# A change to a kernel

A Trainium2 kernel in raw Bass. Each change is traced through the code before it is run; then its result is given, and at the end why.

## The inputs

From the reference program:

~~~python
D_MODEL = 1024
BATCH = 1
SEQ = 256
DEPTH = 2
N_META = 16
CONV_GROUPS = 8
CONV_GROUP_DIM = 64
D_CONV = CONV_GROUPS * CONV_GROUP_DIM
CONV_WIDTH = 3
MLA_HEADS = 8
QK_NOPE = 64
QK_ROPE = 32
V_HEAD = 64
Q_LORA = 256
KV_LORA = 128
D_MLA = MLA_HEADS * V_HEAD
ROPE_BASE = 10000.0
Q_BLOCK = 128
NEG_INF = -1e30
D_FF = 2816
N_BRANCH = 2
ALPHA = (2 * DEPTH) ** 0.25
BETA = (8 * DEPTH) ** -0.25
LN_EPS = 1e-5
RMS_EPS = 1e-6
IN_SPLITS = (D_CONV, D_CONV, D_CONV, Q_LORA, KV_LORA, QK_ROPE, D_MODEL, D_MODEL)
D_IN = sum(IN_SPLITS)
CHUNK = 64
N_BRANCH_2 = 3
POOL_GROUPS = 4
POOL_GW = 128
POOL_W = POOL_GROUPS * POOL_GW
POOL_WINDOWS = (2, 4, 8, 16)
ML_HEADS = 4
ML_DH = 128
ML_W = ML_HEADS * ML_DH
CONV_W = 4
FOX_HEADS = 8
FOX_DH = 64
FOX_W = FOX_HEADS * FOX_DH
N_EXPERTS = 8
TOP_K = 2
D_FF_EXPERT = 3584
MOE_BLOCK = 128
NORM_EPS = 1e-6
IN_SIZES = (POOL_W, ML_W, ML_W, ML_W, ML_W, ML_HEADS, ML_HEADS, FOX_W, FOX_W, FOX_W, FOX_HEADS, N_BRANCH_2 * D_MODEL)
def setup_inputs(seed=0):
    out = dict(first_inputs(seed))
    for name, value in second_inputs(seed + 1).items():
        if name != "x":
            out[name + "_2"] = value
    return out
def setup_inputs(seed=0):
    import zlib
    import numpy as np
    out = dict(_drawn_inputs(seed))
    spreads = {}
    factors = {'mix_b_gate': 8.0,
     'q_norm_g': 8.0,
     'kv_norm_g': 6.786,
     'ml_b_i_2': 64.0,
     'moe_b_router_2': 3.671}
    for name, (base, spread) in spreads.items():
        noise = np.random.default_rng([zlib.crc32(name.encode()), seed]).standard_normal(out[name].shape)
        drawn = base * np.exp(spread * noise) if base else spread * noise
        out[name] = __import__('jax').numpy.asarray(drawn.astype(out[name].dtype))
    for name, factor in factors.items():
        out[name] = (out[name] * factor).astype(out[name].dtype)
    return out
~~~

## The kernel

This version passes the check below. Parts that the changes do not touch are left out, as marked.

~~~python
from contextlib import ExitStack
import numpy as np
import concourse.bass as bass
from concourse import mybir
F32 = mybir.dt.float32
F16 = mybir.dt.float16
U32 = mybir.dt.uint32
I32 = mybir.dt.int32
ALU = mybir.AluOpType
ACT = mybir.ActivationFunctionType
AX = mybir.AxisListType
P = 128
D = 1024
# ... lines 14 to 16 left out
T1 = SEQ + META
T2 = SEQ
DEPTH = 2
FF = 2816
FC = FF // P
FFE = 3584
EC = FFE // P
EXPERTS = 8
HEADS1 = 8
NOPE, ROPE, VH = 64, 32, 64
# ... lines 27 to 37 left out
DOWN_COLS = 256
DOWN_BLOCKS = D // DOWN_COLS
DOWN_GROUPS = 4
class Phase:
    def __init__(self, first, units, size, base, after, gates):
        self.first, self.units, self.size, self.base, self.after, self.gates = first, units, size, base, after, gates
def schedule(rows, first, vec, act, gates, behind):
# ... lines 45 to 47 left out
    for name, units, size, who, outputs, up in rows:
        out[name] = Phase(first + at, units, size, vec if who == "vec" else act, sizes[at + units:at + units + 2], gates)
# ... lines 50 to 52 left out
        gates += outputs if up else 0
    return out, first + at, vec, act, gates
ROWS1 = [
    ("up1", FC, UNIT, "vec", FC, True),
    ("down1", 2 * KC, FC // 2 * P, "vec", KC, False),
# ... lines 58 to 63 left out
    ("up2", FC, UNIT, "vec", FC, True),
    ("down2", 2 * KC, FC // 2 * P, "vec", KC, False),
# ... lines 66 to 75 left out
DENSE2 = [("up", FC, UNIT, "vec", FC, True), ("down", 2 * KC, FC // 2 * P, "vec", KC, False)]
EXPERT2 = [("up", EC, UNIT, "vec", EC, True), ("down", DOWN_BLOCKS * DOWN_GROUPS, EC // DOWN_GROUPS * DOWN_COLS, "vec", 0, False)]
S1, L_UNITS, L_VEC, L_ACT, L_GATES = schedule(ROWS1, 0, 0, 0, 0, [UNIT, UNIT])
# ... lines 79 to 85 left out
V_END0 = S21["branch"].base
# ... lines 87 to 96 left out
def over_units(eng, phase, quads, body, loop=True):
# ... lines 98 to 106 left out
def over_units_ahead(eng, phase, quads, split, take, loop=True):
# ... lines 108 to 126 left out
def allocate(nc, ctx):
    k = Core()
    def sb(name, shape, dt):
        return ctx.enter_context(nc.sbuf_tensor(name, shape, dt))
# ... lines 131 to 139 left out
    ff = sb("ff", [P, EC * T2], F32)
    k.a_hi1 = ff[:, 0:FC * T1 // 2].bitcast(F16).rearrange("p (c t) -> p c t", t=T1)
    k.a_lo1 = ff[:, FC * T1 // 2:FC * T1].bitcast(F16).rearrange("p (c t) -> p c t", t=T1)
    k.a_hi2 = ff[:, 0:EC * T2 // 2].bitcast(F16).rearrange("p (c t) -> p c t", t=T2)
    k.a_lo2 = ff[:, EC * T2 // 2:EC * T2].bitcast(F16).rearrange("p (c t) -> p c t", t=T2)
    k.a_hi3 = ff[:, 0:EC * P // 2].bitcast(F16).rearrange("p (c t) -> p c t", t=P)
    k.a_lo3 = ff[:, EC * P // 2:EC * P].bitcast(F16).rearrange("p (c t) -> p c t", t=P)
# ... lines 147 to 162 left out
    k.d_hi = mix[:, 4 * D:4 * D + DOWN_COLS // 2].bitcast(F16)
    k.d_lo = mix[:, 4 * D + DOWN_COLS // 2:4 * D + DOWN_COLS].bitcast(F16)
    at = 4 * D + DOWN_COLS
# ... lines 166 to 180 left out
    k.pt = ff[:, at:at + 2 * 432].rearrange("p (b t) -> p b t", t=432)
    at += 2 * 432
    k.gm = ff[:, at:at + 2 * T2].rearrange("p (b t) -> p b t", t=T2)
    k.stat = sb("stat", [P, 2, 8], F32)
    k.std = k.sq[:, 6:8, :]
    k.rstd = sb("rstd", [P, 2, T1], F32)
    k.gp = sb("gp", [P, 2, 16], F32)
    k.gx = sb("gx", [P, 2, 16], F32)
    k.ge = sb("ge", [P, 2, 16], F32)
    k.gl = sb("gl", [P, 2, 16], F32)
    k.lf = sb("lf", [P, 2, 12], F32)
    k.cum = sb("cum", [P, 2, 12], F32)
    k.gbias = sb("gbias", [P, DEPTH, 16], F32)
    k.wr = sb("wr", [P, KC, EXPERTS], F32)
    k.rb = sb("rb", [P, EXPERTS], F32)
    k.lg = sb("lg", [P, 2, EXPERTS], F32)
    k.top = sb("top", [P, 2, 8], F32)
    k.topi = sb("topi", [P, 2, 8], U32)
    k.topf = sb("topf", [P, 2, 8], F32)
    k.rt = sb("rt", [P, 2, 8], F32)
    k.ga = sb("ga", [P, 2, EXPERTS], F32)
    k.gb = sb("gb", [P, 2, EXPERTS], F32)
    k.gates = sb("gates", [P, 2, EXPERTS], F32)
# ... lines 204 to 209 stand in the diff
    k.slot_col = sb("slot_col", [P, 1], F32)
    k.ms = sb("ms", [P, 2, 4], F32)
    k.rows = sb("rows", [N1, P], F32)
    k.col = sb("col", [P, N1], F32)
    k.rows2 = sb("rows2", [N2, DEPTH, P], F32)
    k.col2 = sb("col2", [P, DEPTH, N2], F32)
    k.pscale = sb("pscale", [P, DEPTH, 4], F32)
    k.ident = sb("ident", [P, P], F32)
    k.tri = sb("tri", [P, P], F32)
    k.ntri = sb("ntri", [P, 2 * P], F32)
    k.mask = sb("mask", [P, 3 * P], F32)
    k.mean_w = sb("mean_w", [P, P], F32)
    k.ones = sb("ones", [P, P], F32)
    k.cos = sb("cos", [P, T1], F32)
    k.sin = sb("sin", [P, T1], F32)
    k.rot = sb("rot", [P, ROPE], F32)
    k.place = sb("place", [ROPE, 2, QK], F32)
    k.icnt = sb("icnt", [P, 4, 16], F32)
    k.eidx = sb("eidx", [P, EXPERTS], F32)
    k.eps = sb("eps", [P, 3], F32)
    k.ps = ctx.enter_context(nc.psum_tensor("ps", [P, 8, 512], F32))
    k.loaded = [sem(f"loaded{j}") for j in range(SLOTS)]
    k.fox_loaded = [sem(f"fox_loaded{j}") for j in range(SLOTS)]
# ... lines 233 to 235 left out
    k.vec_evac = sem("vec_evac")
    k.act_evac = sem("act_evac")
    k.silu_ready = sem("silu_ready")
    k.ff_ready = sem("ff_ready")
# ... lines 240 to 307 left out
    k.down_hi_ready = sem("down_hi_ready")
# ... lines 309 to 327 left out
def sp_program(sp, k, i, out):
# ... lines 329 to 336 left out
    def chunks(w, c0, c, n0, n):
        return w[c0 * P:(c0 + c) * P, :][:, bass.ds(n0, n)].rearrange("(c p) n -> p c n", p=P)
    def up(phase, q, w_gate, w_up, gate0, up0):
        def unit(trip, j, g, q):
            u = (trip * SLOTS + j) * P
            slot(g, q, (KC, P), chunks(w_gate, 0, KC, u + gate0, P), (KC, P), chunks(w_up, 0, KC, u + up0, P))
        over_units(sp, phase, q, unit)
    def down(phase, q, w, fc):
        half, part = fc // 2, fc // 4
        cut = [(0, part), (part, half - part)]
        def unit(trip, j, g, q):
            m = (trip * 2 + j // 2) * P
            at = (j % 2) * half
            (a0, an), (b0, bn) = cut
            slot(g, q, (an, P), chunks(w, at + a0, an, m, P), (bn, P), chunks(w, at + b0, bn, m, P))
        over_units(sp, phase, q, unit)
    def wide(phase, q, w, col):
        def unit(trip, j, g, q):
            c = col(trip, j)
            slot(g, q, (KC // 2, 256), chunks(w, 0, KC // 2, c, 256), (KC // 2, 256), chunks(w, KC // 2, KC // 2, c, 256))
# ... lines 357 to 359 left out
    with sp.Fori(0, DEPTH) as l:
        q = l * (L_UNITS // SLOTS)
        up(S1["up1"], q, i["ffn1_w_up"][l], i["ffn1_w_up"][l], 0, FF)
        down(S1["down1"], q, i["ffn1_w_down"][l], FC)
# ... lines 364 to 366 left out
        for u in range(16):
            c0 = u * 256 if u < 8 else 1952 + (u - 8) * 256
            slot(win.first + u % SLOTS, q + u // SLOTS, (KC // 2, 256), chunks(w_in, 0, KC // 2, c0, 256),
                 (KC // 2, 256), chunks(w_in, KC // 2, KC // 2, c0, 256))
        for u in range(2):
            n = 4 * QK
            slot(S1["uq"].first + u, q, (1, n), chunks(i["w_uq"][l], 0, 1, u * n, n), (1, n), chunks(i["w_uq"][l], 1, 1, u * n, n))
# ... lines 374 to 376 left out
        def branch(trip, j, g, q):
            m = (trip * SLOTS + j) * P
            slot(g, q, (4, P), chunks(i["w_br_conv"][l], 0, 4, m, P), (4, P), chunks(i["w_br_mla"][l], 0, 4, m, P))
        over_units(sp, S1["branch"], q, branch)
        wide(S1["wo"], q, i["w_o"][l], over)
        up(S1["up2"], q, i["ffn2_w_up"][l], i["ffn2_w_up"][l], 0, FF)
        down(S1["down2"], q, i["ffn2_w_down"][l], FC)
    for l in range(DEPTH):
# ... lines 385 to 388 left out
        slot(g, 0, (KC, 8), chunks(w_in, 0, KC, 2560, 8), (KC, 8), chunks(w_in, 0, KC, 4104, 8))
# ... lines 390 to 395 left out
        def branch2(trip, j, g, q):
            m = (trip * SLOTS + j) * P
            slot(g, q, (4, P), chunks(i["w_br_pool_2"][l], 0, 4, m, P), (4, P), chunks(i["w_br_ml_2"][l], 0, 4, m, P))
            dst = k.w32[:, g % SLOTS, 8 * P:12 * P].rearrange("p (c n) -> p c n", n=P)
            sp.dma_start(dst, chunks(i["w_br_fox_2"][l], 0, 4, m, P)).then_inc(k.fox_loaded[g % SLOTS], 16)
        over_units(sp, s["branch"], 0, branch2)
        wide(s["wout"], 0, i["w_out_2"][l], lambda t, j: (t * SLOTS + j) * 256)
        if l == 0:
            up(s["up"], 0, i["ff_w_gate_2"][0], i["ff_w_up_2"][0], 0, 0)
            down(s["down"], 0, i["ff_w_down_2"][0], FC)
    def moe_round(r):
        with sp.Fori(0, EXPERTS) as e:
            q = (e + r * EXPERTS) * (E_UNITS // SLOTS)
            up(SE["up"], q, i["moe_w_gate_2"][0][e], i["moe_w_up_2"][0][e], 0, 0)
            w = i["moe_w_down_2"][0][e]
            n = EC // DOWN_GROUPS
            def unit(trip, j, g, q):
                c, col = n * j, trip * DOWN_COLS
                slot(g, q, (n // 2, DOWN_COLS), chunks(w, c, n // 2, col, DOWN_COLS),
                     (n - n // 2, DOWN_COLS), chunks(w, c + n // 2, n - n // 2, col, DOWN_COLS))
            over_units(sp, SE["down"], q, unit)
# ... lines 417 to 421 left out
def act_program(act, k, i, out):
    def split(g, q, size):
# ... lines 424 to 430 left out
        act.activation(k.w_hi[:, s, 0:size], k.w32[:, s, 0:size], ACT.Copy, scale=WS).then_inc(k.hi_ready, 1)
    def unit_used(g, q):
        act.wait_ge(k.unit_done, q * SLOTS + (g + 1 + SLOTS))
    def up(phase, q, vec0, gates0, t):
        def take(trip, j, g, q):
            o = trip * SLOTS + j
            unit_used(g, q)
            act.wait_ge(k.vec_evac, vec0 + o + (phase.base + 1))
            act.activation(k.silu[:, j % 2, 0:t], k.ps[:, 2 * (j % 2), 0:t], ACT.Silu, scale=UNW).then_inc(k.silu_ready, 1)
# ... lines 440 to 442 left out
    def layer_norm(n):
# ... lines 444 to 448 left out
        act.activation(k.x_hi[:, :, :], k.h[:, :, :], ACT.Copy).then_inc(k.x_hi_ready, 1)
    def rms_norm(n, to_parts=True):
# ... lines 451 to 453 left out
        if to_parts:
            act.wait_ge(k.h_ready, 3 * DEPTH + n + 1)
            act.activation(k.x_hi[:, :, 0:T2], k.sq[:, :, 0:T2], ACT.Copy).then_inc(k.x_hi_ready, 1)
    def heads(items0, heads0, blocks, heads, exp, last_rows):
        nb = len(blocks)
        items = heads * nb
        def copy(h):
# ... lines 461 to 463 left out
            if last_rows:
                act.activation(k.pt[:, h % 2, 0:416], k.ps[:, 6 + h % 2, 0:416], ACT.Copy)
                act.activation(k.pt[0:last_rows, h % 2, 416:432], k.ps[0:last_rows, 6 + h % 2, 416:432], ACT.Copy).then_inc(k.pt_ready, 1)
            else:
                act.activation(k.pt[:, h % 2, 0:384], k.ps[:, 6 + h % 2, 0:384], ACT.Copy).then_inc(k.pt_ready, 1)
# ... lines 469 to 506 left out
    for c in range(KC):
        act.wait_ge(k.turned, c + 1)
        act.activation(k.h[:, c, :], k.ps[:, 4 + c % 4, 0:T1], ACT.Copy).then_inc(k.turned_out, 1)
    act.drain()
    act.activation(k.x_hi[:, :, :], k.h[:, :, :], ACT.Copy).then_inc(k.x_hi_ready, 1)
    act.wait_ge(k.cols2_turned, 1)
    for l in range(DEPTH):
        cp = act.activation(k.col2[:, l, :], k.ps[:, 6, l * N2:(l + 1) * N2], ACT.Copy)
# ... lines 515 to 517 left out
    with act.Fori(0, DEPTH) as l:
        q, vec0, act0, gates0 = l * (L_UNITS // SLOTS), l * L_VEC, l * L_ACT, l * L_GATES
# ... lines 520 to 527 left out
        up(S1["up1"], q, vec0, gates0 + S1["up1"].gates, T1)
        ahead_only(S1["down1"], q)
        act.wait_ge(k.vec_turned, l + 2)
        act.activation(k.col[:, :], k.ps[:, 6, 0:N1], ACT.Copy).then_inc(k.vec_ready, 1)
        act.drain()
        layer_norm(l * 3)
        def take_win(u, g, q):
            unit_used(g, q)
            b = 2 * (u % 2)
            if u < 8:
                act.activation(k.mix1[:, 2 * u:2 * u + 2, :], k.ps[:, b:b + 2, 0:T1], ACT.Copy, scale=UNW).then_inc(k.act_evac, 1)
            else:
                for c in range(2):
                    n = 2 * (u - 8) + c
                    a = act.activation(k.mix1[:, 16 + n, :], k.ps[:, b + c, 0:T1], ACT.Sigmoid, scale=UNW,
# ... lines 543 to 552 left out
        act.activation(k.std[:, 0, :], k.ps[:, 4, 0:T1], ACT.Sqrt, bias=k.eps[:, 1:2], scale=float(D) / 256)
        act.activation(k.std[:, 1, :], k.ps[:, 5, 0:T1], ACT.Sqrt, bias=k.eps[:, 1:2], scale=float(D) / 128).then_inc(k.lat_std, 1)
        act.wait_ge(k.lat_normed, l + 1)
        act.activation(k.y_hi[:, 2, 0:3, :], k.sq[:, 3:6, :], ACT.Copy).then_inc(k.lat_hi, 1)
# ... lines 557 to 559 left out
        for u, (name, n_out) in enumerate((("uq", 2), ("uq", 2), ("uk", 4), ("uv", 3))):
            g = S1["uq"].first + u
            split(g + AHEAD, q, later[u])
            for o in range(n_out):
# ... lines 564 to 569 left out
                if name == "uq":
                    h = 4 * u + 2 * o
                    a = act.activation(k.qf[0:QK, h:h + 2, :], k.ps[0:QK, b:b + 2, 0:T1], ACT.Copy, scale=UNW)
                elif name == "uk":
                    a = act.activation(k.kf[0:NOPE, 2 * o:2 * o + 2, :], k.ps[0:NOPE, b:b + 2, 0:T1], ACT.Copy, scale=UNW)
                else:
                    n = QB1[o][1]
                    a = act.activation(k.vt1[0:n, o, :], k.ps[0:n, b, :], ACT.Copy, scale=UNW)
                a.then_inc(k.act_evac, 1)
        heads(l * 24, l * 8, QB1, HEADS1, softmax_exp, META)
        for c in range(4):
            act.wait_ge(k.heads_summed, l * 8 + 2 * c + 2)
            act.activation(k.y_hi[:, 1, c, :], k.ps[:, c, 0:T1], ACT.Copy).then_inc(k.y_hi_ready, 1)
# ... lines 583 to 585 left out
        up(S1["up2"], q, vec0, gates0 + S1["up2"].gates, T1)
        ahead_only(S1["down2"], q)
        layer_norm(l * 3 + 2)
    for l in range(DEPTH):
# ... lines 590 to 592 left out
        else:
            act.wait_ge(k.vec_evac, V_LAYER1 + 2)
        rms_norm(2 * l)
        def take_values(trip, j, g, q):
            unit_used(g, q)
            b = 2 * (j % 2)
            act.activation(k.vtok[:, :, 256 * j:256 * j + 256], k.ps[:, b:b + 2, 0:256], ACT.Copy, scale=UNW).then_inc(k.act_evac, 1)
        over_units_ahead(act, s["values"], 0, split, take_values)
        def take_small(trip, j, g, q):
            unit_used(g, q)
            act.activation(k.gp[:, :, :], k.ps[:, 0:2, 0:16], ACT.Copy, scale=UNW).then_inc(k.act_evac, 1)
        over_units_ahead(act, s["small"], 0, split, take_small)
        def take_plain(trip, j, g, q):
# ... lines 606 to 608 left out
            act.activation(k.mix2[:, bass.ds(c, 2), :], k.ps[:, b:b + 2, 0:T2], ACT.Copy, scale=UNW).then_inc(k.act_evac, 1)
# ... lines 610 to 613 left out
        act.activation(k.gl[:, :, :], k.ge[:, :, :], ACT.Exp, scale=-1.0)
        act.drain()
        act.activation(k.ge[:, :, :], k.gl[:, :, :], ACT.Ln, bias=1.0).then_inc(k.gate_ln, 1)
        def take_gated(trip, j, g, q):
# ... lines 618 to 620 left out
            act.activation(k.mix2[:, bass.ds(c, 2), :], k.ps[:, b:b + 2, 0:T2], ACT.Sigmoid, scale=UNW).then_inc(k.act_evac, 1)
# ... lines 622 to 627 left out
        for o in range(2):
            for c in range(2):
                n = 2 * o + c
                a = act.activation(k.pa[:, n, 0:T2], k.ps[:, 2 * o + c, 0:T2], ACT.Copy, scale=k.pscale[:, l, n:n + 1])
# ... lines 632 to 635 left out
        act.wait_ge(k.heads_summed, h0 + ML_HEADS)
        act.activation(k.sq[:, 0:4, 0:T2], k.ps[:, 0:4, 0:T2], ACT.Square).then_inc(k.ml_squared, 1)
        act.wait_ge(k.ml_mean, l + 1)
        act.activation(k.sq[:, 4:8, 0:T2], k.ps[:, 4:6, :].rearrange("p b (h t) -> p (b h) t", t=T2), ACT.Sqrt, bias=k.eps[:, 1:2],
                       scale=float(D) / P).then_inc(k.ml_std, 1)
        act.wait_ge(k.ml_ready, l + 1)
        act.activation(k.y_hi[:, 1, :, 0:T2], k.sq[:, 0:4, 0:T2], ACT.Copy).then_inc(k.ml_hi, 1)
        heads(i0 + 8, h0 + ML_HEADS, QB2, FOX_HEADS, softmax_exp, 0)
        for c in range(4):
            act.wait_ge(k.heads_summed, h0 + ML_HEADS + 2 * c + 2)
            act.activation(k.y_hi[:, 2, c, 0:T2], k.ps[:, c, 0:T2], ACT.Copy).then_inc(k.y_hi_ready, 1)
        ahead_only(s["branch"], 0)
        ahead_only(s["wout"], 0)
        act.wait_ge(k.vec_evac, s["wout"].base + 4 + 2)
        rms_norm(2 * l + 1, to_parts=l == 0)
        if l == 0:
            up(s["up"], 0, 0, s["up"].gates, T2)
            ahead_only(s["down"], 0)
    act.dma_start(k.final_g, i["final_norm_g_2"].rearrange("(a n) -> a n", a=1).broadcast_to([P, D])).then_inc(k.final_g_loaded, 16)
    act.wait_ge(k.xt_turned, 1)
    act.activation(k.xt_hi[:, :, :], k.ps[:, 0:4, :].rearrange("p (b c) n -> p b (c n)", b=2), ACT.Copy).then_inc(k.xt_hi_ready, 1)
    act.wait_ge(k.lg_ready, 1)
    act.activation(k.rt[:, :, 1], k.rt[:, :, 0], ACT.Exp).then_inc(k.lg_exped, 1)
    def expert(r, e, sched):
        n = e + r * EXPERTS
# ... lines 661 to 671 stand in the diff
            expert(r, e, SE)
        expert(r, EXPERTS - 1, SE_LAST)
    moe_round(0)
    act.wait_ge(k.more_ready, 1)
    more = act.value_load(k.more[0:1, 0:1], min_val=0, max_val=1)
    with act.If(more > 0):
        q1 = EXPERTS * (E_UNITS // SLOTS)
        split(E_FIRST, q1, UNIT)
        split(E_FIRST + 1, q1, UNIT)
        moe_round(1)
    act.wait_ge(k.all_added, 1)
    y = k.ps[:, 4:8, :].rearrange("p (b c) n -> p b (c n)", b=2)
    for b in range(2):
        act.activation(k.squares[:, b, :], y[:, b, :], ACT.Square, accum_out=k.ms[:, b, 0:1])
    act.drain()
    act.activation(k.ms[:, :, 1], k.ms[:, :, 0], ACT.Sqrt, bias=k.eps[:, 1:2], scale=1.0 / D).then_inc(k.final_std, 1)
    for b in range(2):
        act.wait_ge(k.row_ready, b + 1)
        act.dma_start(out[0, b * P:(b + 1) * P, :], k.out_rows[:, b, :]).then_inc(k.stored, 16)
    act.wait_ge(k.stored, 32)
def vec_program(vec, k, i, out):
    def split(g, q, size):
        s = g % SLOTS
# ... lines 695 to 701 left out
    def up(phase, q, gates0, t, factor):
        def take(trip, j, g, q):
            o, b = trip * SLOTS + j, j % 2
            vec.wait_ge(k.silu_ready, gates0 + o + (phase.gates + 1))
            vec.wait_ge(k.ff_ready, gates0 + o + (phase.gates + 1))
            vec.scalar_tensor_tensor(k.prod[:, b, 0:t], k.silu[:, b, 0:t], factor * UNW, k.ps[:, 2 * b + 1, 0:t],
                                     ALU.mult, ALU.mult).then_inc(k.vec_evac, 1)
        over_units_ahead(vec, phase, q, split, take)
    def down(phase, q, add):
        def take(trip, j, g, q):
            if (j % 2) == 1:
                unit_used(g, q)
                add(trip * 2 + j // 2, k.ps[:, 2 * (j // 2), :])
        over_units_ahead(vec, phase, q, split, take)
    def add_scaled(m, acc):
        vec.scalar_tensor_tensor(k.h[:, bass.ds(m, 1), :], k.h[:, bass.ds(m, 1), :], WS * ALPHA, acc[:, 0:T1].unsqueeze(1),
                                 ALU.mult, ALU.add).then_inc(k.vec_evac, 1)
    def add_plain(m, acc):
        x = k.h[:, bass.ds(m, 1), META:T1]
        vec.scalar_tensor_tensor(x, acc[:, 0:T2].unsqueeze(1), UNW, x, ALU.mult, ALU.add).then_inc(k.vec_evac, 1)
# ... lines 722 to 777 left out
    vec.sem_inc(k.vec_evac, 2)
    vec.sem_inc(k.vec_turned, 1)
    vec.sem_inc(k.act_evac, 2)
    vec.sem_inc(k.ff_ready, 2)
# ... lines 782 to 788 left out
    with vec.Fori(0, DEPTH) as l:
        q, gates0 = l * (L_UNITS // SLOTS), l * L_GATES
        up(S1["up1"], q, gates0, T1, 0.5)
        down(S1["down1"], q, add_scaled)
# ... lines 793 to 815 left out
        vec.wait_ge(k.act_evac, l * L_ACT + (S1["uq"].base + 4 + 2))
# ... lines 817 to 829 left out
        def take_branch(trip, j, g, q):
            m, b = trip * SLOTS + j, 2 * (j % 2)
            unit_used(g, q)
            vec.scalar_tensor_tensor(k.tmp[:, 0:1, :], k.ps[:, b:b + 1, 0:T1], UNW, k.mix1[:, bass.ds(m + 16, 1), :], ALU.mult, ALU.mult)
            vec.scalar_tensor_tensor(k.tmp[:, 1:2, :], k.ps[:, b + 1:b + 2, 0:T1], UNW, k.mix1[:, bass.ds(m + 24, 1), :],
                                     ALU.mult, ALU.mult).then_inc(k.vec_evac, 1)
# ... lines 836 to 838 left out
            vec.tensor_copy(k.x_hi[:, bass.ds(m, 1), :], k.tmp[:, 2:3, :])
            vec.drain()
            vec.tensor_tensor(k.x_lo[:, bass.ds(m, 1), :], k.tmp[:, 2:3, :], k.x_hi[:, bass.ds(m, 1), :], ALU.subtract).then_inc(k.merged_ready, 1)
        over_units_ahead(vec, S1["branch"], q, split, take_branch)
        def take_wo(trip, j, g, q):
            c, b = (trip * SLOTS + j) * 2, 2 * (j % 2)
            unit_used(g, q)
            h = k.h[:, bass.ds(c, 2), :]
            vec.scalar_tensor_tensor(h, h, WS * ALPHA, k.ps[:, b:b + 2, 0:T1], ALU.mult, ALU.add).then_inc(k.vec_evac, 1)
# ... lines 848 to 850 left out
        up(S1["up2"], q, gates0, T1, 0.5)
        down(S1["down2"], q, add_scaled)
        vec.drain()
        layer_norm(l * 3 + 2, C1["ln_g"] + 2 * KC, C1["ln_b"] + 2 * KC)
    for l in range(DEPTH):
# ... lines 856 to 860 left out
        vec.wait_ge(k.act_evac, s["small"].base + 1 + 2)
# ... lines 862 to 908 left out
        vec.wait_ge(k.act_evac, s["group"].base + 2 + 2)
# ... lines 910 to 916 left out
        def take_branch2(trip, j, g, q):
            m, b = trip * SLOTS + j, 2 * (j % 2)
            unit_used(g, q)
            for n in range(3):
                a = vec.scalar_tensor_tensor(k.tmp[:, n:n + 1, 0:T2], k.ps[:, b + n // 2:b + n // 2 + 1, 256 * (n % 2):256 * (n % 2) + 256], UNW,
                                             k.mix2[:, bass.ds(m + (24 + 8 * n), 1), :], ALU.mult, ALU.mult)
            a.then_inc(k.vec_evac, 1)
# ... lines 924 to 928 left out
            vec.tensor_copy(k.x_hi[:, bass.ds(m, 1), 0:T2], k.prod[:, 1:2, 0:T2])
            vec.drain()
            vec.tensor_tensor(k.x_lo[:, bass.ds(m, 1), 0:T2], k.prod[:, 1:2, 0:T2], k.x_hi[:, bass.ds(m, 1), 0:T2], ALU.subtract).then_inc(k.merged_ready, 1)
        over_units_ahead(vec, s["branch"], 0, split, take_branch2)
        def take_wout(trip, j, g, q):
            c, b = (trip * SLOTS + j) * 2, 2 * (j % 2)
            unit_used(g, q)
            x = k.h[:, bass.ds(c, 2), META:T1]
            vec.scalar_tensor_tensor(x, k.ps[:, b:b + 2, 0:T2], UNW, x, ALU.mult, ALU.add).then_inc(k.vec_evac, 1)
# ... lines 938 to 940 left out
        if l == 0:
            up(s["up"], 0, 0, T2, 1.0)
            down(s["down"], 0, add_plain)
# ... lines 944 to 972 left out
    for b in range(2):
        vec.scalar_tensor_tensor(k.gates[:, b, :], k.gb[:, b, :], k.rt[:, b, 4:5], k.ga[:, b, :], ALU.mult, ALU.add)
# ... lines 975 to 977 left out
    vec.tensor_tensor(k.xt_lo[:, :, :], k.ps[:, 0:4, :].rearrange("p (b c) n -> p b (c n)", b=2), k.xt_hi[:, :, :], ALU.subtract).then_inc(k.xt_ready, 1)
    def dispatch(r):
        spread = k.ps[:, 0:4, :].rearrange("p b (e t) -> p (b e) t", t=T2)
        vec.wait_ge(k.sel_spread, r + 1)
        if r == 0:
            vec.tensor_reduce(k.most[:, :], spread, AX.XY, ALU.max)
            vec.drain()
            vec.tensor_scalar(k.more[:, :], k.most[:, :], float(P), None, ALU.is_gt).then_inc(k.more_ready, 1)
        vec.tensor_scalar(k.to_token[:, :, :], spread, -float(P * r), k.slot_col[:, 0:1], ALU.add, ALU.is_equal).then_inc(k.choice_ready, 1)
        for b in range(2):
            for e in range(EXPERTS):
                vec.tensor_scalar(k.to_slot[:, b, e, :], k.slots[:, :], float(P * r), k.sel[:, b, e:e + 1], ALU.add, ALU.is_equal)
        vec.wait_ge(k.gate_spread, r + 1)
        for e in range(EXPERTS):
            a = vec.scalar_tensor_tensor(k.squares[:, 0, e * P:e * P + T2 // 2].bitcast(F16), k.to_token[:, e, :], UNW, spread[:, e, :],
                                         ALU.mult, ALU.mult, accum_out=k.slot_gate[:, e:e + 1])
        a.then_inc(k.slots_ready, 1)
    def expert(r, e, sched):
        n = e + r * EXPERTS
        q = n * (E_UNITS // SLOTS)
        vec.wait_ge(k.xe_hi_ready, n + 1)
        vec.tensor_copy(k.x_lo[:, :, 0:P], k.ps[:, 2:4, :].rearrange("p b (c s) -> p (b c) s", s=P)).then_inc(k.xe_ready, 1)
        up(sched["up"], q, n * EC, P, 1.0)
# ... lines 1001 to 1007 stand in the diff
        dispatch(r)
        with vec.Fori(0, EXPERTS - 1) as e:
            expert(r, e, SE)
        expert(r, EXPERTS - 1, SE_LAST)
    moe_round(0)
    more = vec.value_load(k.more[0:1, 0:1], min_val=0, max_val=1)
    with vec.If(more > 0):
        q1 = EXPERTS * (E_UNITS // SLOTS)
        split(E_FIRST, q1, UNIT)
        split(E_FIRST + 1, q1, UNIT)
        moe_round(1)
    vec.wait_ge(k.final_g_loaded, 16)
    vec.wait_ge(k.final_std, 1)
    vec.reciprocal(k.ms[:, :, 2], k.ms[:, :, 1])
    vec.drain()
    y = k.ps[:, 4:8, :].rearrange("p (b c) n -> p b (c n)", b=2)
    for b in range(2):
        vec.scalar_tensor_tensor(k.out_rows[:, b, :], y[:, b, :], k.ms[:, b, 2:3], k.final_g, ALU.mult, ALU.mult).then_inc(k.row_ready, 1)
def pool_program(pool, k, i, out):
    def up(phase, vec0, t, a_hi, a_lo):
        def take(trip, j, g, q):
            o, b = trip * SLOTS + j, j % 2
            pool.wait_ge(k.vec_evac, vec0 + o + (phase.base + 2 + 1))
            pool.sem_inc(k.pool_steps, 1)
            pool.tensor_copy(a_hi[:, bass.ds(o, 1), :], k.prod[:, b:b + 1, 0:t])
            pool.drain()
            pool.tensor_tensor(a_lo[:, bass.ds(o, 1), :], k.prod[:, b:b + 1, 0:t], a_hi[:, bass.ds(o, 1), :], ALU.subtract).then_inc(k.ff_ready, 1)
# ... lines 1035 to 1038 left out
    with pool.Fori(0, DEPTH) as l:
        up(S1["up1"], l * L_VEC, T1, k.a_hi1, k.a_lo1)
        pool.wait_ge(k.act_evac, l * L_ACT + (S1["win"].base + 6 + 2))
# ... lines 1042 to 1057 left out
        up(S1["up2"], l * L_VEC, T1, k.a_hi1, k.a_lo1)
    for l in range(DEPTH):
        s = S20 if l == 0 else S21
        pool.wait_ge(k.act_evac, s["plain"].base + 10 + 2)
# ... lines 1062 to 1101 left out
        if l == 0:
            up(s["up"], 0, T2, k.a_hi2, k.a_lo2)
    def moe_round(r):
        with pool.Fori(0, EXPERTS) as e:
            up(SE["up"], (e + r * EXPERTS) * EC, P, k.a_hi3, k.a_lo3)
# ... lines 1107 to 1111 left out
def pe_program(pe, k, i, out):
    def parts(acc, w_hi, w_lo, x_hi, x_lo, first, last):
        pe.matmul(acc, w_hi, x_hi, start=first, stop=False)
        pe.matmul(acc, w_hi, x_lo, start=False, stop=False)
        return pe.matmul(acc, w_lo, x_hi, start=False, stop=last)
    def chain(acc, s, tiles, x_hi, x_lo, first=True, last=True):
        for n, (c, m, kc) in enumerate(tiles):
            a = parts(acc, k.w_hi[:, s, c:c + m], k.w_lo[:, s, c:c + m], x_hi[:, kc, :], x_lo[:, kc, :],
                      first and n == 0, last and n == len(tiles) - 1)
        return a
    def stand_alone():
        pe.sem_inc(k.pe_steps, 1)
    def weights(g, q):
        pe.wait_ge(k.parts_ready, q * SLOTS + (g + 1 + SLOTS))
    def all_out(vec, act):
        pe.wait_ge(k.vec_evac, vec)
        pe.wait_ge(k.act_evac, act)
    def up(phase, q, vec0, x_hi, x_lo, t):
        def unit(trip, j, g, q):
            s, b = g % SLOTS, 2 * (j % 2)
            weights(g, q)
            pe.wait_ge(k.vec_evac, vec0 + (trip * SLOTS + j) + (phase.base + 1))
            for n in range(2):
# ... lines 1135 to 1145 stand in the diff
                  first=not second, last=bool(second)).then_inc(k.unit_done, 1)
        over_units(pe, phase, q, unit)
    def wide(phase, q, evac, evac0, x_hi, x_lo, t):
        def unit(trip, j, g, q):
            s, b = g % SLOTS, 2 * (j % 2)
            weights(g, q)
            pe.wait_ge(evac, evac0 + (trip * SLOTS + j) + (phase.base + 1))
            for n in range(2):
                a = chain(k.ps[:, b + n, 0:t], s, [(kc * 256 + n * P, P, kc) for kc in range(KC)], x_hi, x_lo)
            a.then_inc(k.unit_done, 1)
        over_units(pe, phase, q, unit)
    def layer_norm(n, vec):
        pe.wait_ge(k.vec_evac, vec)
        for c in range(KC):
            a = pe.matmul(k.ps[:, 4, 0:T1], k.mean_w[:, :], k.h[:, c, :], start=c == 0, stop=c == KC - 1)
        a.then_inc(k.ln_mean, 1)
        pe.wait_ge(k.ln_squared, n + 1)
        for c in range(KC):
            a = pe.matmul(k.ps[:, 5, 0:T1], k.mean_w[:, :], k.sq[:, c, :], start=c == 0, stop=c == KC - 1)
        a.then_inc(k.ln_var, 1)
    def rms_norm(n):
        pe.wait_ge(k.rms_squared, n + 1)
        for c in range(KC):
            a = pe.matmul(k.ps[:, 4, 0:T2], k.mean_w[:, :], k.sq[:, c, 0:T2], start=c == 0, stop=c == KC - 1)
        a.then_inc(k.rms_mean, 1)
    def heads(items0, heads0, qb, kb, heads, score, value, acc, free):
        nb = len(qb)
        items = heads * nb
        def turn(n):
# ... lines 1175 to 1179 left out
            if queries < P:
                stand_alone()
# ... lines 1182 to 1185 left out
        def sum_values(h):
            pe.wait_ge(k.pt_ready, heads0 + h + 1)
            total = qb[-1][0] + qb[-1][1]
            for n, (k0, col, width, q0) in enumerate(kb):
                a = pe.matmul(acc(h, q0, total), value(h, n, width), k.pt[0:width, h % 2, col:col + total - q0],
# ... lines 1191 to 1199 left out
            if n + 2 < items:
                score_next(n + 2)
            turn(n)
            if n >= nb + 1 and (n - nb - 1) % nb == 0:
                sum_values((n - nb - 1) // nb)
        sum_values(heads - 1)
    pe.wait_ge(k.const_loaded, 16 * N_CONST)
    pe.wait_ge(k.consts_set, 1)
    pe.wait_ge(k.tokens_loaded, 32)
    for c in range(KC):
        if c >= 4:
            pe.wait_ge(k.turned_out, c - 3)
        for b, (at, n) in enumerate(((0, META), (META, P), (META + P, P))):
            a = pe.transpose(k.ps[:, 4 + c % 4, at:at + n], k.tokens[0:n, b, c * P:(c + 1) * P], k.ident[0:n, 0:n])
        a.then_inc(k.turned, 1)
    pe.wait_ge(k.rows2_loaded, 16 * 6)
    pe.wait_ge(k.turned_out, KC)
    for l in range(DEPTH):
        a = pe.transpose(k.ps[:, 6, l * N2:(l + 1) * N2], k.rows2[:, l, :], k.ident[0:N2, 0:N2])
    a.then_inc(k.cols2_turned, 1)
    pe.wait_ge(k.cols2_ready, 1)
    with pe.Fori(0, DEPTH) as l:
        q, vec0, act0, gates0 = l * (L_UNITS // SLOTS), l * L_VEC, l * L_ACT, l * L_GATES
# ... lines 1223 to 1232 stand in the diff
        pe.wait_ge(k.x_ready, l * 3 + 2)
        stand_alone()
        wide(S1["win"], q, k.act_evac, act0, k.x_hi, k.x_lo, T1)
        pe.wait_ge(k.lat_squared, l + 1)
        pe.matmul(k.ps[:, 4, 0:T1], k.mean_w[:, :], k.sq[:, 0, :], start=True, stop=False)
        pe.matmul(k.ps[:, 4, 0:T1], k.mean_w[:, :], k.sq[:, 1, :], start=False, stop=True)
        pe.matmul(k.ps[:, 5, 0:T1], k.mean_w[:, :], k.sq[:, 2, :], start=True, stop=True).then_inc(k.lat_mean, 1)
        for n in range(2):
            a = pe.matmul(k.ps[0:QK, 6 + n, 0:T1], k.place[:, n, :], k.mix1[0:ROPE, 15, :], start=True, stop=True)
        a.then_inc(k.kr_placed, 1)
        pe.wait_ge(k.lat_ready, l + 1)
        x_hi, x_lo = k.y_hi[:, 2], k.y_lo[:, 2]
        o = 0
        def acc_free(o):
            pe.wait_ge(k.act_evac, act0 + (S1["uq"].base + o + 1))
        for u in range(2):
            g = S1["uq"].first + u
            weights(g, q)
            for pair in range(2):
                acc_free(o)
                for n in range(2):
                    c = (2 * pair + n) * QK
                    a = chain(k.ps[0:QK, 2 * (o % 2) + n, 0:T1], g % SLOTS, [(kc * 4 * QK + c, QK, kc) for kc in range(2)], x_hi, x_lo)
# ... lines 1256 to 1268 left out
        for b, (first, n, _) in enumerate(QB1):
            acc_free(o)
            acc, t = k.ps[0:n, 2 * (o % 2), :], slice(first, first + n)
            pe.matmul(acc, x_hi[:, 2, t], k.w_hi[:, s, 0:512], start=True, stop=False)
            pe.matmul(acc, x_lo[:, 2, t], k.w_hi[:, s, 0:512], start=False, stop=False)
            a = pe.matmul(acc, x_hi[:, 2, t], k.w_lo[:, s, 0:512], start=False, stop=True)
            a.then_inc(k.unit_done if b == 2 else k.latent_out, 1)
            o += 1
        pe.wait_ge(k.act_evac, act0 + (S1["uq"].base + 4 + 2))
        pe.wait_ge(k.k_full, l + 1)
        r = slice(NOPE, QK)
        for n in range(2):
            if n:
                pe.wait_ge(k.q_rot_used, l * 2 + 1)
            stand_alone()
            for h in range(4):
                a = pe.matmul(k.ps[r, 4 + h, 0:T1], k.rot[r, :], k.qf[r, 4 * n + h, :], start=True, stop=True)
            a.then_inc(k.q_turned, 1)
        pe.wait_ge(k.q_full, l + 1)
        all_out(vec0 + (S1["branch"].base + 2), act0 + (S1["uv"].base + 3 + 2))
        def mla_score(h, j, b, first, queries, keys):
            return pe.matmul(k.ps[0:queries, 4 + b, 0:keys], k.qf[0:QK, h, first:first + queries], k.kf[0:QK, h, 0:keys], start=True, stop=True)
        heads(l * 24, l * 8, QB1, KB1, HEADS1, mla_score,
              lambda h, n, width: k.vt1[0:width, n, h * VH:(h + 1) * VH],
              lambda h, q0, total: k.ps[VH * (h % 2):VH * (h % 2) + VH, h // 2, q0:total], k.masked)
        pe.wait_ge(k.y_ready, l + 1)
        pe.wait_ge(k.conv_ready, l + 1)
        stand_alone()
        def branch(trip, j, g, q):
            s, b = g % SLOTS, 2 * (j % 2)
            weights(g, q)
            pe.wait_ge(k.vec_evac, vec0 + (trip * SLOTS + j) + (S1["branch"].base + 1))
            for n in range(2):
                a = chain(k.ps[:, b + n, 0:T1], s, [(n * 512 + c * P, P, c) for c in range(4)], k.y_hi[:, n], k.y_lo[:, n])
            a.then_inc(k.unit_done, 1)
        over_units(pe, S1["branch"], q, branch)
        pe.wait_ge(k.merged_ready, l * KC + KC)
        stand_alone()
        wide(S1["wo"], q, k.vec_evac, vec0, k.x_hi, k.x_lo, T1)
        layer_norm(l * 3 + 1, vec0 + (S1["wo"].base + 4 + 2))
# ... lines 1309 to 1317 stand in the diff
        s = S20 if l == 0 else S21
        rms_norm(2 * l)
        pe.wait_ge(k.x_ready, 3 * DEPTH + 2 * l + 2)
        all_out((DEPTH * L_VEC if l == 0 else V_LAYER1) + 2, s["values"].base + 2)
        def values(trip, j, g, q):
            st, b = g % SLOTS, 2 * (j % 2)
            weights(g, q)
            pe.wait_ge(k.act_evac, s["values"].base + j + 1)
            for t in range(2):
                for kc in range(KC):
                    a = parts_turned(k.ps[:, b + t, 0:256], st, kc * 256, 256, kc, t, kc == 0, kc == KC - 1)
            a.then_inc(k.unit_done, 1)
        def parts_turned(acc, st, c, n, kc, t, first, last):
            tok = slice(t * P, (t + 1) * P)
            pe.matmul(acc, k.x_hi[:, kc, tok], k.w_hi[:, st, c:c + n], start=first, stop=False)
            pe.matmul(acc, k.x_lo[:, kc, tok], k.w_hi[:, st, c:c + n], start=False, stop=False)
            return pe.matmul(acc, k.x_hi[:, kc, tok], k.w_lo[:, st, c:c + n], start=False, stop=last)
        over_units(pe, s["values"], 0, values)
        g = s["small"].first
        weights(g, 0)
        pe.wait_ge(k.act_evac, s["small"].base + 2)
        for t in range(2):
            for half in range(2):
                for kc in range(KC):
                    a = parts_turned(k.ps[:, t, 8 * half:8 * half + 8], g % SLOTS, half * KC * 8 + kc * 8, 8, kc, t, kc == 0, kc == KC - 1)
        a.then_inc(k.unit_done, 1)
        pe.wait_ge(k.act_evac, s["plain"].base + 2)
# ... lines 1345 to 1353 left out
        all_out(s["branch"].base + 2, s["group"].base + 2)
# ... lines 1355 to 1359 left out
        all_out(s["branch"].base + 2, s["group"].base + 2 + 2)
# ... lines 1361 to 1379 left out
              lambda h, q0, total: k.ps[:, h, q0:total], k.probs_ready)
        pe.wait_ge(k.ml_squared, l + 1)
        for h in range(ML_HEADS):
            a = pe.matmul(k.ps[:, 4 + h // 2, (h % 2) * T2:(h % 2) * T2 + T2], k.mean_w[:, :], k.sq[:, h, 0:T2], start=True, stop=True)
        a.then_inc(k.ml_mean, 1)
        pe.wait_ge(k.ml_ready, l + 1)
        heads(i0 + 2 * ML_HEADS, h0 + ML_HEADS, QB2, KB2, FOX_HEADS, fox_score,
              lambda h, n, width: k.vtok[:, n, 512 + h * FOX_DH:512 + (h + 1) * FOX_DH],
              lambda h, q0, total: k.ps[FOX_DH * (h % 2):FOX_DH * (h % 2) + FOX_DH, h // 2, q0:total], k.masked)
        pe.wait_ge(k.y_ready, DEPTH + l + 1)
        pe.wait_ge(k.ml_parts, l + 1)
        def branch2(trip, j, g, q):
            st, b = g % SLOTS, 2 * (j % 2)
            weights(g, q)
            pe.wait_ge(k.vec_evac, (trip * SLOTS + j) + (s["branch"].base + 1))
            for n in range(3):
                a = chain(k.ps[:, b + n // 2, 256 * (n % 2):256 * (n % 2) + 256], st, [(n * 512 + c * P, P, c) for c in range(4)],
                          k.y_hi[:, n, :, 0:T2], k.y_lo[:, n, :, 0:T2])
            a.then_inc(k.unit_done, 1)
        over_units(pe, s["branch"], 0, branch2)
        pe.wait_ge(k.merged_ready, (DEPTH + l) * KC + KC)
        wide(s["wout"], 0, k.vec_evac, 0, x_hi, x_lo, T2)
        rms_norm(2 * l + 1)
# ... lines 1403 to 1410 stand in the diff
            a = pe.matmul(k.ps[:, 4, t * EXPERTS:(t + 1) * EXPERTS], k.sq[:, c, t * P:(t + 1) * P], k.wr[:, c, :], start=c == 0, stop=c == KC - 1)
    a.then_inc(k.routed, 1)
    for t in range(2):
        for c in range(KC):
            a = pe.transpose(k.ps[:, 2 * t + c // 4, (c % 4) * P:(c % 4 + 1) * P], k.sq[:, c, t * P:(t + 1) * P], k.ident[:, :])
    a.then_inc(k.xt_turned, 1)
    pe.wait_ge(k.member_ready, 1)
    pe.matmul(k.ps[:, 5, 0:EXPERTS], k.tri[:, :], k.member[:, 0, :], start=True, stop=True)
    pe.matmul(k.ps[:, 5, EXPERTS:2 * EXPERTS], k.ones[:, :], k.member[:, 0, :], start=True, stop=False)
    pe.matmul(k.ps[:, 5, EXPERTS:2 * EXPERTS], k.tri[:, :], k.member[:, 1, :], start=False, stop=True).then_inc(k.rank_summed, 1)
    pe.wait_ge(k.sel_ready, 1)
    pe.wait_ge(k.zeros_set, 1)
    for b in range(4):
        pe.matmul(k.ps[:, 4 + b, :], k.zeros[:, 0:P], k.zeros, start=True, stop=False)
    for t in range(2):
        for c in range(KC):
            pe.matmul(k.ps[:, 4 + 2 * t + c // 4, (c % 4) * P:(c % 4 + 1) * P], k.h[:, c, META + t * P:META + (t + 1) * P], k.ident[:, :],
                      start=False, stop=False)
    pe.wait_ge(k.xt_ready, 1)
    def spread_columns(x):
        for e in range(EXPERTS):
            for t in range(2):
                a = pe.matmul(k.ps[:, e // 2, (e % 2) * T2 + t * P:(e % 2) * T2 + (t + 1) * P],
                              x[:, t, e:e + 1].broadcast_to([P, P]), k.ident[:, :], start=True, stop=True)
        return a
    y = k.ps[:, 4:8, :].rearrange("p b n -> p (b n)")
    def expert(r, e, sched):
        n = e + r * EXPERTS
        q = n * (E_UNITS // SLOTS)
        for part, x in enumerate((k.xt_hi, k.xt_lo)):
            for c in range(KC):
                for t in range(2):
                    a = pe.matmul(k.ps[:, 2 * part + c // 4, (c % 4) * P:(c % 4 + 1) * P], x[:, t, c * P:(c + 1) * P],
                                  k.to_slot[:, t, bass.ds(e, 1), :], start=t == 0, stop=t == 1)
        a.then_inc(k.gathered, 1)
# ... lines 1446 to 1458 stand in the diff
                pe.matmul(acc, k.a_lo3[:, ff, :], k.w_hi[:, s, w], start=False, stop=False)
                a = pe.matmul(acc, k.a_hi3[:, ff, :], k.w_lo[:, s, w], start=False, stop=ff == EC - 1)
            a.then_inc(k.unit_done, 1)
            if trip and j == 0:
                add_block(trip - 1)
        def add_block(block):
            pe.wait_ge(k.down_ready, n * DOWN_BLOCKS + block + 1)
            for t in range(2):
                for x in (k.d_hi, k.d_lo):
                    pe.matmul(y[:, block * DOWN_COLS + t * D:(block + 1) * DOWN_COLS + t * D],
                              k.to_token[:, bass.ds(e, 1), t * P:(t + 1) * P].rearrange("p a t -> p (a t)"), x, start=False, stop=False)
        over_units(pe, sched["down"], q, unit, loop=False)
        add_block(DOWN_BLOCKS - 1)
    def moe_round(r):
        spread_columns(k.sel).then_inc(k.sel_spread, 1)
        pe.wait_ge(k.choice_ready, r + 1)
        spread_columns(k.gates).then_inc(k.gate_spread, 1)
        pe.wait_ge(k.slots_ready, r + 1)
        with pe.Fori(0, EXPERTS - 1) as e:
            expert(r, e, SE)
        expert(r, EXPERTS - 1, SE_LAST)
    moe_round(0)
    pe.wait_ge(k.more_ready, 1)
# ... lines 1482 to 1506 left out
def constants():
# ... lines 1508 to 1510 left out
    half = ROPE // 2
    rot = np.zeros((P, ROPE), np.float32)
    place = np.zeros((ROPE, 2, QK), np.float32)
    for m in range(half):
        rot[NOPE + m + half, m], rot[NOPE + m, m + half] = -1.0, 1.0
        place[m + half, 1, NOPE + m], place[m, 1, NOPE + m + half] = -1.0, 1.0
# ... lines 1517 to 1544 left out
~~~

## The check

Each version is built for the chip and then run in the instruction-level simulator with its race detector on. The run must end, and the outputs must be finite and agree with the reference within bounds. A version can fail by a data race, a semaphore race, a deadlock, NaN or inf, wrong values, a read of memory that it has not written, or a refusal by the build. The simulator fills memory that was never written with NaN and refuses most reads of bytes that still belong to an earlier tile.

## Change 1, to the kernel above

~~~diff
--- before.py
+++ after.py
@@ -204,6 +204,7 @@
     k.member = sb("member", [P, 2, EXPERTS], F32)
     k.sel = sb("sel", [P, 2, EXPERTS], F32)
     k.slot_gate = sb("slot_gate", [P, EXPERTS], F32)
+    k.gate_now = sb("gate_now", [P, 1], F32)
     k.most = sb("most", [P, 1], F32)
     k.more = sb("more", [P, 1], I32)
     k.slots = sb("slots", [P, P], F32)
@@ -661,11 +662,13 @@
         q = n * (E_UNITS // SLOTS)
         act.wait_ge(k.gathered, n + 1)
         act.activation(k.x_hi[:, :, 0:P], k.ps[:, 0:2, :].rearrange("p b (c s) -> p (b c) s", s=P), ACT.Copy).then_inc(k.xe_hi_ready, 1)
+        act.activation(k.gate_now[:, :], k.slot_gate[:, bass.ds(e, 1)], ACT.Copy)
+        act.drain()
         up(sched["up"], q, n * EC, None, P)
         def take_block(trip, j, g, q):
             if j == DOWN_GROUPS - 1:
                 unit_used(g, q)
-                act.activation(k.d_hi, k.ps[:, 2 + trip % 2, 0:DOWN_COLS], ACT.Copy, scale=k.slot_gate[:, bass.ds(e, 1)]).then_inc(k.down_hi_ready, 1)
+                act.activation(k.d_hi, k.ps[:, trip % 2, 0:DOWN_COLS], ACT.Copy, scale=k.gate_now[:, 0:1]).then_inc(k.down_hi_ready, 1)
         over_units_ahead(act, sched["down"], q, split, take_block, loop=False)
     def moe_round(r):
         with act.Fori(0, EXPERTS - 1) as e:
@@ -1001,7 +1004,7 @@
         def take_block(trip, j, g, q):
             if j == DOWN_GROUPS - 1:
                 vec.wait_ge(k.down_hi_ready, n * DOWN_BLOCKS + trip + 1)
-                vec.scalar_tensor_tensor(k.d_lo, k.ps[:, 2 + trip % 2, 0:DOWN_COLS], k.slot_gate[:, bass.ds(e, 1)], k.d_hi,
+                vec.scalar_tensor_tensor(k.d_lo, k.ps[:, trip % 2, 0:DOWN_COLS], k.slot_gate[:, bass.ds(e, 1)], k.d_hi,
                                          ALU.mult, ALU.subtract).then_inc(k.down_ready, 1)
         over_units_ahead(vec, sched["down"], q, split, take_block, loop=False)
     def moe_round(r):
@@ -1135,11 +1138,12 @@
                 a = chain(k.ps[:, b + n, 0:t], s, [(n * D + kc * P, P, kc) for kc in range(KC)], x_hi, x_lo)
             a.then_inc(k.unit_done, 1)
         over_units(pe, phase, q, unit)
-    def down(phase, q, vec0, a_hi, a_lo, t, fc):
+    def down(phase, q, vec0, gates, a_hi, a_lo, t, fc):
         half = fc // 2
         def unit(trip, j, g, q):
             second = j % 2
             weights(g, q)
+            pe.wait_ge(k.ff_ready, gates + (2 + (1 + second) * half))
             if not second:
                 pe.wait_ge(k.vec_evac, vec0 + (trip * 2 + j // 2) + (phase.base + 1))
             chain(k.ps[:, 2 * (j // 2), 0:t], g % SLOTS, [(c * P, P, second * half + c) for c in range(half)], a_hi, a_lo,
@@ -1223,10 +1227,7 @@
         pe.wait_ge(k.x_ready, l * 3 + 1)
         stand_alone()
         up(S1["up1"], q, vec0, k.x_hi, k.x_lo, T1)
-        pe.wait_ge(k.ff_ready, gates0 + FC + 2)
-        all_out(vec0 + (S1["down1"].base + 2), act0 + 2)
-        stand_alone()
-        down(S1["down1"], q, vec0, k.a_hi1, k.a_lo1, T1, FC)
+        down(S1["down1"], q, vec0, gates0, k.a_hi1, k.a_lo1, T1, FC)
         pe.wait_ge(k.vec_loaded, l * 96 + 96)
         pe.transpose(k.ps[:, 6, 0:N1], k.rows[:, :], k.ident[0:N1, 0:N1]).then_inc(k.vec_turned, 1)
         layer_norm(l * 3, vec0 + (S1["down1"].base + KC + 2))
@@ -1309,9 +1310,7 @@
         pe.wait_ge(k.x_ready, l * 3 + 3)
         stand_alone()
         up(S1["up2"], q, vec0, k.x_hi, k.x_lo, T1)
-        pe.wait_ge(k.ff_ready, gates0 + 2 * FC + 2)
-        stand_alone()
-        down(S1["down2"], q, vec0, k.a_hi1, k.a_lo1, T1, FC)
+        down(S1["down2"], q, vec0, gates0 + FC, k.a_hi1, k.a_lo1, T1, FC)
         layer_norm(l * 3 + 2, vec0 + (S1["down2"].base + KC + 2))
     x_hi, x_lo = k.x_hi[:, :, 0:T2], k.x_lo[:, :, 0:T2]
     for l in range(DEPTH):
@@ -1403,8 +1402,7 @@
         if l == 0:
             pe.wait_ge(k.x_ready, 3 * DEPTH + 2 * l + 3)
             up(s["up"], 0, 0, x_hi, x_lo, T2)
-            pe.wait_ge(k.ff_ready, s["up"].gates + FC + 2)
-            down(s["down"], 0, 0, k.a_hi2, k.a_lo2, T2, FC)
+            down(s["down"], 0, 0, s["up"].gates, k.a_hi2, k.a_lo2, T2, FC)
     pe.wait_ge(k.h_ready, 3 * DEPTH + 2 * DEPTH)
     for t in range(2):
         for c in range(KC):
@@ -1446,13 +1444,15 @@
         pe.wait_ge(k.xe_ready, n + 1)
         stand_alone()
         up(sched["up"], q, n * EC, k.x_hi[:, :, 0:P], k.x_lo[:, :, 0:P], P)
-        pe.wait_ge(k.ff_ready, n * EC + (sched["up"].gates + EC + 2))
-        stand_alone()
         chunks = EC // DOWN_GROUPS
         def unit(trip, j, g, q):
             s = g % SLOTS
             weights(g, q)
-            acc = k.ps[:, 2 + trip % 2, 0:DOWN_COLS]
+            if trip == 0:
+                pe.wait_ge(k.ff_ready, n * EC + (sched["up"].gates + 2 + (j + 1) * chunks))
+            if trip < 2 and j == 0:
+                pe.wait_ge(k.vec_evac, n * EC + (sched["down"].base + 1))
+            acc = k.ps[:, trip % 2, 0:DOWN_COLS]
             for c in range(chunks):
                 ff, w = j * chunks + c, slice(c * DOWN_COLS, (c + 1) * DOWN_COLS)
                 pe.matmul(acc, k.a_hi3[:, ff, :], k.w_hi[:, s, w], start=ff == 0, stop=False)
~~~

### Trace

1. Hunks in order.
 - `allocate`: new `k.gate_now`, [P,1] F32 in SBUF.
 - ACT `expert`: a copy of `slot_gate[:, e]` into `gate_now`, then a drain; `take_block` reads bank `trip % 2` instead of `2 + trip % 2` and scales by `gate_now`.
 - VectorE `take_block`: the same bank change for `d_lo`.
 - PE `down`: new `gates` argument and a per-half wait on `ff_ready`.
 - PE S1 down1: the `ff_ready` wait, `all_out` and `stand_alone` go.
 - PE S1 down2: the `ff_ready` wait and `stand_alone` go.
 - PE dense down: the `ff_ready` wait goes.
 - PE `expert`: the whole `ff_ready` wait and `stand_alone` go; waits per j on `ff_ready` and on `vec_evac` come in; `acc` moves to banks 0 and 1.

2. `gate_now` space and legality. It grows SBUF by 4 bytes a partition before padding. The total cannot be formed because allocations are left out. Input, output and scale are [P,1] F32 in SBUF, and the Trainium skill's ScalarE page gives scale as an immediate or a per-partition pointer operand. The partition starts are 0. The dynamic column `bass.ds(e, 1)` was already used on this tensor.

3. Is `slot_gate` written before the moved read? VectorE writes it in `dispatch` through `accum_out`, ending with `a.then_inc(k.slots_ready, 1)`. PE waits for `slots_ready` r+1, then gathers and increments `gathered`. ACT reads after `act.wait_ge(k.gathered, n + 1)`. This holds for n=0, 7 and 8. Round 1 overwrites `slot_gate` only after `sel_spread` 2, which PE reaches after `down_ready` for expert 7, itself behind ACT's `down_hi_ready`. The early read is covered at both ends.

4. Is `gate_now` read stale on the same engine? A [P,1] value used as the next op's scale is exactly the case that the skill's VectorE page warns about, ScalarE included. Here `act.drain()` stands directly after the copy, and 28 silus with waits follow before the first use. In the other direction, expert n+1 overwrites it after `gathered` n+2. PE increments that after `add_block(3)`, which waited for `down_ready`, which VectorE gave after `down_hi_ready` of block 3. That increment sits on ACT's last read of `gate_now`, so the overwrite is ordered too.

5. MoE `ff_ready` values. EC=28, chunks=7. `ff_ready` starts at 2 and Pool adds one after each `a_lo` tile, whose `a_hi` precedes it with a drain. For n=0 with offset G=`up.gates`: j=0 waits G+9 (tiles 0..6), j=1 G+16, j=2 G+23, j=3 G+30. Unit j reads `ff = j * chunks + c`, tiles 7j..7j+6. The old wait was G+EC+2 = G+30, equal to the last. Trips 1..3 come after trip 0 in PE order. n=7 adds 196 throughout. The counts match tile for tile.

6. Which up banks are live when the down starts? Up unit u uses banks `2 * (j % 2)` and the next: u=26 uses 0,1 and u=27 uses 2,3. The evacuation of u brings `vec_evac` to n*EC + up.base + 3 + u, since it starts 2 ahead. The new wait is n*EC + down.base + 1. With down.base = up.base + 28, as the surviving waits with `S1["down1"].base` also use it for their phase, it is up.base + 29, so u=26 is out. VectorE's evacuation itself follows `silu_ready`, so ACT's read of bank 0 is finished as well. PE then writes bank 0 while ACT and VectorE may read 2 and 3. The old banks would collide here; the new ones do not. The expert down adds no `vec_evac`: its row has 0 outputs and it increments `down_ready`.

7. Reuse of the two accumulators. Trip 0 uses bank 0 and trip 1 bank 1. `add_block(0)` runs after trip 1, j=0 and waits for `down_ready` 1, so ACT and VectorE have left bank 0 before trip 2 writes it. `add_block(1)` runs in trip 2, j=0, so bank 1 is free for trip 3. Trip 1's own first write to bank 1 follows u=26's evacuation. Both reader lines use `trip % 2`, the same bank as `acc`. `start=ff == 0` begins each group, and no other group is open in banks 0 or 1; y lives in 4..7, so its open sums keep their bits.

8. Next expert's gather writes banks 0..3. Banks 0 and 1 are released by the last `down_ready`. Are 2 and 3, last used by u=27, released? The j=3 wait for G+30 includes Pool's tile 27, which needed VectorE's evacuation of u=27. PE passes that wait before the gather. `spread_columns` in round 1, if taken, is behind the same waits.

9. Dense and S1 down. FC=22, half=11. Unit `second=0` waits gates+13 and reads tiles 0..10; `second=1` waits gates+24 and reads 11..21. Old waits: gates0+24 for down1, gates0+46 for down2 (now gates0+22+24), `up.gates`+24 for the dense one. All agree. Trip 3 repeats satisfied waits.

10. S1 banks without `all_out`. Output 0 goes to bank 0 and waits vec0 + base + 1, so u=20 (banks 0,1) is out. Output 1 goes to bank 2 and waits base + 2, so u=21 is out. Output 2 waits base + 3, output 0's evacuation. The `act0 + 2` part covered ACT's evacuations of earlier layers. For l=1, PE has already waited in layer 0 for `uv.base + 3 + 2`, before the heads. Bank 6, used by the following transpose, was last read by ACT before `pt_ready` or `cols2_ready` stages that precede the present `x_ready`; the exact line issuing `cols2_ready` is left out.

11. Could the shared semaphores now race? `ff_ready` has VectorE's `sem_inc` 2 and Pool's increments. Pool's first follows a product on VectorE, after the `sem_inc`. For win in layer 0, `act_evac` ≥ 1 is met by VectorE's early `sem_inc` 2, which PE has already seen ordered through `vec_evac` products; ACT's first increment needs win's own `unit_done`. Only one order exists.

12. Overwrites of `a_hi`/`a_lo`. Pool writes tiles of the next up only after `vec_evac` from that up. Its matmuls follow all down matmuls, and the skill has matmuls complete in program order. Starting down earlier does not expose the old tiles.

13. Deadlock? PE at down waits for Pool tiles, which depend on VectorE, ACT and up units already issued. ACT and VectorE splitting ahead wait for earlier `unit_done` values, and neither needs a down unit to finish an up. The bodies of the ahead loops are left out, but their order is unchanged. No cycle shows.

14. The lost `stand_alone()`. It only increments `pe_steps`; no printed line waits on it. The dense down ran without one, and several waits in a row stand before matmuls elsewhere. In the MoE down `a_hi3` is stationary, loaded by LDWEIGHTS, which the array may pull ahead of running matmuls; the `ff_ready` wait stands in PE's stream before that load is issued. What the builder does with three adjacent waits inside a loop is not printed, and this is a small residue.

15. Forecast: no fault was found. The riskiest access is trip 0's write to bank 0 with up still draining. It is closed by `pe.wait_ge(k.vec_evac, n * EC + (sched["down"].base + 1))` together with the move to banks 0 and 1. A pass is expected.

Verdict before the run: it passes the check (chance of passing: 84 in 100).

### Result

The version passed the check.

## Why change 1 passed

A near version read memory that it had not written, or went out of bounds:

~~~text
RuntimeError: Attempt to read data for sbuf tensor slot_gate (id: 42) accessed memory that's uninitialized
~~~

From that version to this one:

~~~diff
--- before.py
+++ after.py
@@ -661,7 +661,8 @@
         n = e + r * EXPERTS
         q = n * (E_UNITS // SLOTS)
-        act.activation(k.gate_now[:, :], k.slot_gate[:, bass.ds(e, 1)], ACT.Copy)
         act.wait_ge(k.gathered, n + 1)
         act.activation(k.x_hi[:, :, 0:P], k.ps[:, 0:2, :].rearrange("p b (c s) -> p (b c) s", s=P), ACT.Copy).then_inc(k.xe_hi_ready, 1)
+        act.activation(k.gate_now[:, :], k.slot_gate[:, bass.ds(e, 1)], ACT.Copy)
+        act.drain()
         up(sched["up"], q, n * EC, None, P)
         def take_block(trip, j, g, q):
~~~

The likeliest break was the moved read of `k.slot_gate`. Once, `take_block` read it on ACT, long after dispatch; now `act.activation(k.gate_now[:, :], k.slot_gate[:, bass.ds(e, 1)], ACT.Copy)` reads it at the head of each expert.

VectorE writes the gates through `accum_out` and then gives `slots_ready`. PE waits for that, gathers, and increments `k.gathered`. So `act.wait_ge(k.gathered, n + 1)`, standing before the copy, orders the read after the write; this chain is in the code.

The near version had the copy above that wait. For n=0 nothing printed on ACT held it behind `dispatch(0)`, and the message names `slot_gate` as uninitialized. It also lacked `act.drain()`, but the message is about the other tensor. In round 1 the early copy could have taken round 0's gates: not run.

The earlier start of the down phase holds by counts. The waits G+9, G+16, G+23 and G+30 (G is `sched["up"].gates`, n=0) cover seven tiles each. The `vec_evac` wait is up.base+29, the evacuation of up unit 26, which frees banks 0 and 1.

On a chip. No chip run of this version is shown, and a pass in the simulator leaves that open.

The trace in hindsight. The forecast was right, and step 3 decided it by following `slots_ready` to `gathered`. Steps 5, 6, 7 and 9 recount correctly.

Step 4 is false in "exactly the case that the skill's VectorE page warns about, ScalarE included": the ScalarE case there is an accumulator output used as the next op's `scale`. Here it is a plain activation output, with a drain and 28 silus before its use. The step's conclusion stands.

Steps 10 and 13 rested partly on left-out lines, the issue of `cols2_ready` and the ahead loops. Step 14 guessed at three adjacent waits. The pass settles those doubts for the build and the simulator only.

To carry over. When a read of a value from another engine is hoisted to the head of a loop body, check that it stands after the wait whose semaphore chain begins at the writer, above all on the first trip.
